# A change to a kernel

A Trainium2 kernel in raw Bass for eight cores. Each change is traced through the code before it is run; then its result is given, and at the end why.

## The inputs

From the reference program:

~~~python
D_MODEL = 2048
BATCH = 32
SEQ = 256
DEPTH = 1
DEC_BATCH = 8
DEC_SEQ = 1024
PAST_LEN = 256
GRID_W = 64
HEAD_DIM = 128
N_HEADS_TOTAL = D_MODEL // HEAD_DIM
N_HEADS_A = N_HEADS_TOTAL // 2
N_HEADS_B = N_HEADS_TOTAL - N_HEADS_A
N_KV_B = max(1, N_HEADS_B // 4)
MIX_WIDTH = N_HEADS_TOTAL * HEAD_DIM
WIN_H = 8
WIN_W = 16
D_FF = 5632
ROPE_THETA = 10000.0
EPS = 1e-6
Q_BLOCK = 128
NEG_INF = -1e30
A_WIDTH = N_HEADS_A * HEAD_DIM
B_Q_WIDTH = N_HEADS_B * HEAD_DIM
B_KV_WIDTH = N_KV_B * HEAD_DIM
IN_COLS = 3 * A_WIDTH + B_Q_WIDTH + 2 * B_KV_WIDTH
kernel_name = "hybrid_natten_gqa_dit_step"
def setup_inputs(seed: int = 0) -> dict:
    key = jax.random.key(seed)
    ks = jax.random.split(key, 24)
    f32 = jnp.float32
    nrm = lambda k, s, sc: jax.random.normal(k, s, f32) * sc
    return {
        "x_prompt": nrm(ks[0], (BATCH, SEQ, D_MODEL), 1.0),
        "x_sample": nrm(ks[1], (DEC_BATCH, DEC_SEQ, D_MODEL), 1.0),
        "c": nrm(ks[2], (DEC_BATCH, D_MODEL), 1.0),
        "cache_a_k": nrm(ks[3], (DEC_BATCH, DEPTH, N_HEADS_A, PAST_LEN, HEAD_DIM), 1.0),
        "cache_a_v": nrm(ks[4], (DEC_BATCH, DEPTH, N_HEADS_A, PAST_LEN, HEAD_DIM), 1.0),
        "cache_b_k": nrm(ks[5], (DEC_BATCH, DEPTH, N_KV_B, PAST_LEN, HEAD_DIM), 1.0),
        "cache_b_v": nrm(ks[6], (DEC_BATCH, DEPTH, N_KV_B, PAST_LEN, HEAD_DIM), 1.0),
        "c_ctx": nrm(ks[7], (D_MODEL,), 1.0),
        "w_mod": nrm(ks[8], (DEPTH, D_MODEL, 6 * D_MODEL), D_MODEL ** -0.5),
        "b_mod": nrm(ks[9], (DEPTH, 6 * D_MODEL), 0.01),
        "g_attn_pre": 1.0 + nrm(ks[10], (DEPTH, D_MODEL), 0.01),
        "g_attn_post": 1.0 + nrm(ks[11], (DEPTH, D_MODEL), 0.01),
        "g_ffn_pre": 1.0 + nrm(ks[12], (DEPTH, D_MODEL), 0.01),
        "g_ffn_post": 1.0 + nrm(ks[13], (DEPTH, D_MODEL), 0.01),
        "w_in": nrm(ks[14], (DEPTH, D_MODEL, IN_COLS), D_MODEL ** -0.5),
        "rpb": nrm(ks[15], (DEPTH, N_HEADS_A, 2 * WIN_H - 1, 2 * WIN_W - 1), 0.1),
        "g_qnorm": 1.0 + nrm(ks[16], (DEPTH, HEAD_DIM), 0.01),
        "g_knorm": 1.0 + nrm(ks[17], (DEPTH, HEAD_DIM), 0.01),
        "w_out": nrm(ks[18], (DEPTH, MIX_WIDTH, D_MODEL), MIX_WIDTH ** -0.5),
        "w_up": nrm(ks[19], (DEPTH, D_MODEL, 2 * D_FF), D_MODEL ** -0.5),
        "conv_w": nrm(ks[20], (DEPTH, 3, 2 * D_FF), 3 ** -0.5),
        "conv_b": nrm(ks[21], (DEPTH, 2 * D_FF), 0.01),
        "w_down": nrm(ks[22], (DEPTH, D_FF, D_MODEL), D_FF ** -0.5),
    }
~~~

## The kernel

This version passes the check below. Parts that the changes do not touch are left out, as marked.

~~~python
import numpy as np
from contextlib import ExitStack
import concourse.bass as bass
import concourse.mybir as mybir
from concourse.bass_utils import run_bass_kernel_spmd
F32 = mybir.dt.float32
BF16 = mybir.dt.bfloat16
AF = mybir.ActivationFunctionType
ALU = mybir.AluOpType
AX = mybir.AxisListType
D = 2048
T = 1024
NT = 8
DFF = 5632
EPS = 1e-6
SCALE = 128 ** -0.5
NEG = -30000.0
# ... lines 18 to 24 stand in the diff
        self.eng = eng
        self.fn = fn
        self.deps = []
        self.signal = False
        self.sem = None
        self.val = 0
        self.dma = dma
class Sched:
# ... lines 33 to 35 left out
        self.banks = {}
# ... lines 37 to 79 left out
    def add(self, eng, fn, outs, ins, rk=(), wk=(), dma_sem=None):
        op = Op(eng, fn, dma_sem is not None)
# ... lines 82 to 88 left out
        if op.dma:
            p = self.dma_prev.get(dma_sem)
# ... lines 91 to 93 left out
            c = self.dma_cnt.get(dma_sem, 0) + 16
            self.dma_cnt[dma_sem] = c
            op.sem = dma_sem
            op.val = c
        rd, wr = set(rk), set(wk)
        for lst, dst in ((ins, rd), (outs, wr)):
# ... lines 100 to 112 left out
        ch = ("d", dma_sem) if op.dma else eng
# ... lines 114 to 136 left out
    def emit_block(self, block, sems, dma_sems):
        for eng in COMPUTE:
            c = 0
            for op in self.streams[eng]:
                if not op.dma:
# ... lines 142 to 144 left out
                    op.sem = eng
        S = self
        def run(eng, e):
            known = {}
            for op in S.streams[eng]:
                need = {}
                for d in op.deps:
                    key = ("d", d.sem) if d.dma else ("c", d.sem)
# ... lines 153 to 159 left out
                if op.dma:
                    ins.then_inc(dma_sems[op.sem], 16)
# ... lines 162 to 181 left out
H_AT, OT_AT, W_AT = 0, 32, (64, 80, 96)
B_AT, A_AT = 112, 144
WX_AT, E_AT = 112, 128
S_AT = 172
def build_program(stop_after=None):
    nc = bass.Bass("TRN2", target_bir_lowering=False)
    def din(name, shape):
        DRAM.add(name)
        return nc.dram_tensor(name, list(shape), F32, kind="ExternalInput")
    def dout(name, shape):
        DRAM.add(name)
        return nc.dram_tensor(name, list(shape), F32, kind="ExternalOutput")
# ... lines 194 to 197 left out
    cbk = din("cbk", (2, 256, 128)).ap()
    cbv = din("cbv", (2, 256, 128)).ap()
    w_mod = din("w_mod", (D, 6 * D)).ap()
# ... lines 201 to 207 stand in the diff
    w_up = din("w_up", (D, 2 * DFF)).ap()
    conv_w = din("conv_w", (3, 2 * DFF)).ap()
# ... lines 210 to 212 left out
    ropeR_d = din("ropeR", (128, 2, 8, 32)).ap()
    ropeK_d = din("ropeK", (128, 2, 32)).ap()
    mask_d = din("maskrev", (64, 64)).ap()
    yg = [dout("yp", (T, D)).ap(), dout("ys", (T, D)).ap()]
# ... lines 217 to 222 left out
    S = Sched()
    dsem_keys = []
    def op(eng, method, **kw):
        outs = [kw[k] for k in OUT_KEYS if isinstance(kw.get(k), bass.AP)]
        ins = [kw[k] for k in IN_KEYS if isinstance(kw.get(k), bass.AP)]
        return S.add(eng, lambda e, m=method, kw=kw: CALL[m](e, kw), outs, ins)
    def dma(eng, out, in_, sem, rk=(), wk=()):
# ... lines 230 to 235 stand in the diff
            return es.enter_context(nc.sbuf_tensor(name, list(shape), dt))
        M = sb("M", (128, 200 * 512), BF16)
        identf = sb("identf", (128, 128), F32)
# ... lines 239 to 251 stand in the diff
        PSB = PS[:, :].bitcast(BF16)
        def mb(at, n):
            o = int(at * 512)
            return M[:, o:o + n]
        def mf(at, n):
            o = int(at * 512)
            return M[:, o:o + 2 * n].bitcast(F32)
        ropeR = mf(138, 512).rearrange("p (z t d) -> p z t d", z=2, t=8)
        def bank(b, n=512):
            return PS[:, b * 512:b * 512 + n]
        def bankb(b, n=1024):
            return PSB[:, b * 1024:b * 1024 + n]
# ... lines 264 to 270 stand in the diff
        def mm(out, lhsT, rhs, start, stop, **kw):
# ... lines 272 to 279 left out
        def wadd(name, parts, shape, at, need=()):
            at_of[name] = len(plan)
            plan.append((name, parts, shape, at, need))
# ... lines 283 to 297 left out
        def mark(t):
            tokens.add(t)
            w_pump()
        def w_get(name):
            i = at_of[name]
            assert i < state["issued"], ("not loaded yet", name)
            a, b = plan[i][2]
            return mb(plan[i][3], a * b).rearrange("p (a b) -> p a b", a=a)
# ... lines 306 to 308 left out
        w_mod3 = w_mod.rearrange("(c p) n -> p c n", p=128)
        w_in3 = w_in.rearrange("(c p) n -> p c n", p=128)
        w_out3 = w_out.rearrange("(c p) n -> p c n", p=128)
# ... lines 312 to 314 left out
        IN_COL = {"qA0": 0, "qA1": 512, "kA0": 1024, "kA1": 1536, "vA0": 2048, "vA1": 2560, "qB0": 3072, "qB1": 3584, "kvB": 4096}
        rot = [0]
# ... lines 317 to 357 stand in the diff
        dma("sp", stg0[0:16, :, :], cond.ap().rearrange("r (c p) -> c r p", p=128), "c1")
        for i, (g_d, g_t) in enumerate(((g_qn, gq_bc), (g_kn, gk_bc))):
# ... lines 360 to 366 left out
        condT = mf(192, 32)
        op("dve", "tensor_copy", out=condT, in_=PS[:, 0:32])
# ... lines 369 to 375 stand in the diff
        GSEL = {1: 0, 2: 1, 4: 2, 5: 3}
        mod_home = {}
        def mod_begin(v, at, sem):
            mod_home[v] = (mf(at, 512), mf(at + 2, 512))
            mv, gg = mod_home[v]
# ... lines 381 to 387 stand in the diff
            for cc in range(4):
                for j in range(4):
                    mm(PS[32 * j:32 * j + 32, b * 512:(b + 1) * 512], scT[:, 4 * cq + cc, :], W[:, cc, j * 512:(j + 1) * 512],
                       cc == 0, cc == 3, tile_position=(0, 32 * j))
            w_done(nm)
            op("dve", "tensor_tensor", out=mv, in0=bank(b), in1=mv, op=ALU.add)
            if cq == 3:
                if v in (1, 4):
                    op("dve", "scalar_tensor_tensor", out=mv, in0=mv, scalar=1.0, in1=gg, op0=ALU.add, op1=ALU.mult)
                elif v in (2, 5):
                    op("dve", "tensor_tensor", out=mv, in0=mv, in1=gg, op=ALU.mult)
                if v in (2, 5):
                    vi = 0 if v == 2 else 1
                    for j in range(4):
# ... lines 402 to 412 stand in the diff
            return G
        hT = mb(H_AT, 16384).rearrange("p (c t) -> p c t", c=16)
# ... lines 415 to 420 left out
        def put_raw(t, xn, b0, b1):
# ... lines 422 to 424 left out
            for hf, bb in ((0, b0), (1, b1)):
# ... lines 426 to 429 left out
                else:
                    op("dve", "tensor_copy", out=dst, in_=src)
        def modulate(g, vi, t0, t1):
# ... lines 433 to 444 stand in the diff
                    rs = rstd(ss, 1, 1.0 / D)
                    op("dve", "tensor_scalar", out=xn, in0=xt, scalar1=rs, scalar2=None, op0=ALU.mult)
                if pend is not None:
# ... lines 448 to 469 stand in the diff
        class Side:
            def __init__(self, gen, total):
                self.gen = gen
                self.total = total
                self.t = 0.0
                self.live = True
            def step(self):
                try:
                    self.t += next(self.gen)
                except StopIteration:
                    self.live = False
                return self.live
            def finish(self):
                while self.step():
                    pass
        def corun(main, main_total, side, share=1.0):
            t = 0.0
            t0 = side.t
            want = (side.total - side.t) * share / main_total
            for c in main:
                t += c
                while side.live and side.t - t0 < t * want:
                    if not side.step():
                        break
        def run_all(gen):
            for _ in gen:
                pass
# ... lines 497 to 499 left out
        def views_B():
            return (mb(B_AT, 8192).rearrange("p (h t) -> p h t", h=8), mb(B_AT + 16, 2560).rearrange("p (h t) -> p h t", h=2),
# ... lines 502 to 513 stand in the diff
            else:
                qv, kv, vv = views_B()
            if nm[:2] == "qA" or (nm[:2] == "kA" and g == 1):
                for hh in range(4):
                    for tb in range(2):
                        b = nbank()
# ... lines 520 to 525 stand in the diff
                                op("dve", "tensor_scalar", out=qv[:, hh, tb * 512:(tb + 1) * 512].rearrange("p (r q) -> p r q", q=64),
                                   in0=bank(b).rearrange("p (r q) -> p r q", q=64)[:, :, ::-1], scalar1=SCALE, scalar2=None, op0=ALU.mult)
                            else:
                                op("dve", "tensor_scalar", out=qv[:, hh, tb * 512:(tb + 1) * 512], in0=bank(b), scalar1=SCALE,
                                   scalar2=None, op0=ALU.mult)
# ... lines 531 to 536 stand in the diff
                    icnt[0] += 1
                    ic = icnt[0]
# ... lines 539 to 569 stand in the diff
                if g == 0:
                    op("act", "copy", out=stg, in_=bank(b))
# ... lines 572 to 576 left out
            else:
# ... lines 578 to 600 left out
                if g == 1:
# ... lines 602 to 609 left out
                    for bb in range(2):
                        op("dve", "tensor_tensor", out=o5[:, :, :, bb, :], in0=s5[:, :, :, bb, :], in1=q5[:, :, :, bb, :],
# ... lines 612 to 627 stand in the diff
            pend.append(go)
        def cache_A(half, at, b):
            qv, kv, vv = views_A()
            for ch in range(2):
                dma("pool", vv[:, ch, :, :], cav[4 * half:4 * half + 4, ch * 128:(ch + 1) * 128, :].rearrange("h s d -> s h d"), "cv%d" % ch)
                st = mb(at + ch, 512).rearrange("p (h d) -> p h d", h=4)
                dma("pool", st, cak[4 * half:4 * half + 4, ch * 128:(ch + 1) * 128, :].rearrange("h s d -> s h d"), "ck%d" % ch)
            def go():
                for ch in range(2):
                    st = mb(at + ch, 512)
                    for h in range(4):
# ... lines 639 to 665 stand in the diff
            op("dve", "memset", ap=TM[0:64, :, 8:10, :], constant=NEG)
            op("dve", "memset", ap=TM[64:128, :, 0:1, :], constant=NEG)
            op("dve", "memset", ap=TM[64:128, :, 9:10, :], constant=NEG)
        def attn_A1(heads, half, ready):
# ... lines 670 to 770 left out
        def attn_B(g, sbanks, ozb, ready):
# ... lines 772 to 782 left out
            for i in range(ns + LAG):
                if i < ns:
# ... lines 785 to 787 left out
                    n = u["n"]
# ... lines 789 to 795 stand in the diff
                    u = units[ui]
# ... lines 797 to 804 left out
                    if cs[-1] == last:
                        r = rz[ui % 2][:, 0:n]
                        if g == 0:
                            op("act", "activation", out=r, in_=bank(zb)[:, 0:n], func=AF.Ln)
                            op("act", "activation", out=r, in_=r, func=AF.Exp, scale=-1.0)
                        else:
# ... lines 811 to 881 stand in the diff
            ready = lambda h, qdone=qdone: qdone[0] > h
            sA = Side((attn_A1 if g else attn_A0)(range(4), 1, ready), 52.0 if g else 12.0)
            t = 0.0
            for c in q1():
# ... lines 886 to 888 left out
                while sA.live and sA.t < lim - 1.5 and k < 3:
# ... lines 890 to 898 stand in the diff
            x_t = [mf(160 + 8 * i, 2048) for i in range(2)]
            xn_t = [mb(176 + 4 * i, 2048) for i in range(2)]
            junk = mb(192, 512)
# ... lines 902 to 905 left out
            def out_mm(t, j):
                W = w_get("out%d_%d" % (g, j))
# ... lines 908 to 927 left out
            for t in range(6):
                for j in range(4):
                    out_mm(t, j)
# ... lines 931 to 938 stand in the diff
                for t in (6, 7):
# ... lines 940 to 972 left out
            for qd in range(4):
                for (c0, ncz) in EG:
                    nm = "up%d_%d_%d" % (g, qd, c0)
                    W = w_get(nm)
# ... lines 977 to 998 left out
                    w_done(nm)
# ... lines 1000 to 1014 stand in the diff
                    return order[(dn[0] - 1) % len(order)]
                def down_mm(t, W, b, ks):
                    for k in ks:
                        mm(bank(b), gT[:, k, t * 128:(t + 1) * 128], W[:, k, :], k == 0, k == 10)
                def down_ev(t, j, b, ss=None):
                    f = f_t[t][:, j * 512:(j + 1) * 512]
                    if qd == 0:
                        op("act", "copy", out=f, in_=bank(b))
# ... lines 1023 to 1030 stand in the diff
                        bs = {}
                        pre = min(len(order), NT) if j == 0 else 0
# ... lines 1033 to 1035 left out
                        for t in range(NT):
                            if t < pre:
                                down_mm(t, W, bs[t], (10,))
# ... lines 1039 to 1075 stand in the diff
            S.emit_block(block, sems, dsems)
    return nc
# ... lines 1078 to 1092 left out
    half = 64
# ... lines 1094 to 1101 left out
    cs = np.clip(col - 8, 0, 48)
    valid = (col[None, :] >= cs[:, None]) & (col[None, :] < cs[:, None] + 16)
    mask = np.where(valid, 0.0, NEG).astype(np.float32)[::-1].copy()
    return R, K, mask, np.eye(128, dtype=np.float32)
def _rows(v):
    out = np.zeros((128, 512), np.float32)
# ... lines 1108 to 1113 stand in the diff
           conv_w, conv_b, w_down, _stop_after=None):
    f = lambda a: np.ascontiguousarray(np.asarray(a, dtype=np.float32))
# ... lines 1116 to 1121 left out
    bm = f(b_mod)[0]
    shared = {
# ... lines 1124 to 1130 stand in the diff
    in_maps = []
    for i in range(8):
# ... lines 1133 to 1147 left out
        outs.append(np.concatenate([R[i][n] for i in range(8)], axis=0)[:, None])
    return tuple(np.ascontiguousarray(o, dtype=np.float32) for o in outs)
~~~

## The check

Each version is built for the chip and then run in the instruction-level simulator with its race detector on. The run must end, and the outputs must be finite and agree with the reference within bounds. A version can fail by a data race, a semaphore race, a deadlock, NaN or inf, wrong values, a read of memory that it has not written, or a refusal by the build. The simulator fills memory that was never written with NaN and refuses most reads of bytes that still belong to an earlier tile.

## Change 1, to the kernel above

~~~diff
--- before.py
+++ after.py
@@ -18,7 +18,7 @@
 COMPUTE = ("pe", "act", "dve", "pool")
 IN_KEYS = ("in_", "in0", "in1", "lhsT", "rhs", "identity", "bias", "scale", "scalar", "scalar1", "scalar2")
 OUT_KEYS = ("out", "accum_out", "ap")
-CELL = {"M": 256, "stats": 4, "modcols": 128}
+CELL = {"M": 256, "stats": 4, "fstat": 16, "negB": 4, "modcols": 128}
 class Op:
     __slots__ = ("eng", "fn", "deps", "signal", "sem", "val", "dma")
     def __init__(self, eng, fn, dma):
@@ -201,7 +201,7 @@
     bmodr = din("bmodr", (6, 128, 512)).ap()
     gmodr = din("gmodr", (4, 128, 512)).ap()
     w_in = din("w_in", (D, 4608)).ap()
-    rpbpad = din("rpbpad", (1, 120 * 31 + 128))
+    rpbt = din("rpbt", (64, 8, 960)).ap()
     g_qn = din("g_qnorm", (1, 128))
     g_kn = din("g_knorm", (1, 128))
     w_out = din("w_out", (D, D)).ap()
@@ -230,6 +230,10 @@
         if sem not in dsem_keys:
             dsem_keys.append(sem)
         return S.add(eng, lambda e, o=out, i=in_: e.dma_start(out=o, in_=i), [out], [in_], rk, wk, dma_sem=sem)
+    def dma_add(out, in_, sem, rk=(), wk=()):
+        if sem not in dsem_keys:
+            dsem_keys.append(sem)
+        return S.add("pool", lambda e, o=out, i=in_: e.dma_start(out=o, in_=i, accum_op=ALU.add), [out], [in_], rk, wk, dma_sem=sem)
     with ExitStack() as es:
         es.enter_context(nc.allow_non_contiguous_dma(reason="small strided param loads"))
         def sb(name, shape, dt):
@@ -239,13 +243,14 @@
         identb = sb("identb", (128, 128), BF16)
         modcols = sb("modcols", (128, 4, 2, 16), F32)
         taps = sb("taps", (128, 4, 88), F32)
-        stats = sb("stats", (128, 256), F32)
+        stats = sb("stats", (128, 224), F32)
         epst = sb("epst", (128, 1), F32)
+        fstat = sb("fstat", (128, 32), F32)
         gq_bc = sb("gq_bc", (128, 128), F32)
         gk_bc = sb("gk_bc", (128, 128), F32)
         maskb = sb("maskb", (128, 64), BF16)
         onesb = sb("onesb", (128, 128), BF16)
-        negB = sb("negB", (128, 2), F32)
+        negB = sb("negB", (128, 4), F32)
         scT = sb("scT", (128, 16, 32), BF16)
         ropeK = sb("ropeK_s", (128, 2, 32), F32)
         PS = es.enter_context(nc.psum_tensor("PS", [128, 4096], F32))
@@ -264,7 +269,7 @@
         stat_i = [0]
         def newstat(n=1):
             i = stat_i[0]
-            if i + n > 256:
+            if i + n > 224:
                 i = 0
             stat_i[0] = i + n
             return stats[:, i:i + n]
@@ -317,41 +322,63 @@
         def slot():
             rot[0] += 1
             return W_AT[(rot[0] - 1) % 3]
-        def add_mod(v, cq, at=None):
-            wadd("m%d_%d" % (v, cq), [(w_mod3[:, 4 * cq:4 * cq + 4, v * D:(v + 1) * D], 0, 2048)], (4, 2048), slot() if at is None else at,
-                 ("E0",) if at is not None else ())
+        def add_mod(v, cq, at=None, need=()):
+            wadd("m%d_%d" % (v, cq), [(w_mod3[:, 4 * cq:4 * cq + 4, v * D:(v + 1) * D], 0, 2048)], (4, 2048), slot() if at is None else at, need)
         def add_in(g, nm):
             c0 = IN_COL[nm]
             wadd("in%d%s" % (g, nm), [(w_in3[:, :, c0:c0 + 512], 0, 512)], (16, 512), slot())
+        GROUPS = (1, 0)
         for v in (1, 0):
             for cq in range(4):
                 add_mod(v, cq)
         ORDER = ("qA0", "kA0", "vA0", "kvB", "qB0", "qB1", "kA1", "vA1", "qA1")
-        MODS = [(2, 0), (2, 1), (2, 2), (2, 3), (3, 0), (3, 1), (3, 2), (3, 3)]
-        for g in range(2):
-            for n, nm in enumerate(ORDER):
+        MODS = {"qA0": [], "kA0": [(2, 0)], "vA0": [(2, 1), (2, 2), (2, 3)], "kvB": [(3, 0)], "qB0": [(3, 1)], "qB1": [(3, 2)], "kA1": [(3, 3)],
+                "vA1": [(4, 0)], "qA1": [(4, 1)]}
+        MOD_AT = {(2, 0): 32, (2, 1): 48, (2, 2): 112}
+        early = [("in", "qA0"), ("in", "kA0"), ("m", (2, 0)), ("in", "vA0"), ("m", (2, 1)), ("m", (2, 2)), ("m", (2, 3))]
+        for g in GROUPS:
+            out_at = [0, 0, 0, WX_AT]
+            if g == GROUPS[0]:
+                for kind, what in early:
+                    if kind == "in":
+                        add_in(g, what)
+                    else:
+                        add_mod(*what, MOD_AT.get(what), ("S",) if what == (2, 0) else ())
+            for nm in ORDER[3 if g == GROUPS[0] else 0:]:
                 add_in(g, nm)
-                if g == 0 and n < 8:
-                    add_mod(*MODS[n])
-            for j in range(4):
-                wadd("out%d_%d" % (g, j), [(w_out3[:, :, j * 512:(j + 1) * 512], 0, 512)], (16, 512), slot() if j < 3 else WX_AT,
-                     () if j < 3 else ("X%d" % g,))
-            if g == 0:
-                for cq in range(4):
-                    add_mod(4, cq, E_AT)
+                if g == GROUPS[0]:
+                    for m in MODS[nm]:
+                        add_mod(*m)
+            s0 = [slot() for _ in range(3)]
+            if g == GROUPS[0]:
+                homes = (s0[0], s0[2], s0[1], WX_AT)
+            else:
+                homes = (s0[0], s0[1], s0[2], WX_AT)
+            def add_out(j):
+                wadd("out%d_%d" % (g, j), [(w_out3[:, :, j * 512:(j + 1) * 512], 0, 512)], (16, 512), homes[j], ("X%d" % g,) if j == 3 else ())
+            add_out(0)
+            if g != GROUPS[0]:
+                add_out(1)
+            add_out(3)
+            if g == GROUPS[0]:
+                add_mod(4, 2, E_AT, ("X%d" % g,))
+                add_out(1)
+            add_out(2)
+            if g == GROUPS[0]:
+                add_mod(4, 3, E_AT)
             for qd in range(4):
                 for (c0, ncz) in EG:
                     i0 = 11 * qd + c0
                     first = qd == 0 and c0 == 0
                     wadd("up%d_%d_%d" % (g, qd, c0), [(w_up3[:, :, i0 * 128:(i0 + ncz) * 128], 0, ncz * 128),
                                                       (w_up3[:, :, DFF + i0 * 128:DFF + (i0 + ncz) * 128], 256, 256 + ncz * 128)],
-                         (16, 512), E_AT if first else slot(), ("E%d" % g,) if first else ())
+                         (16, 512), E_AT if first else slot(), ("X%d" % g,) if first else ())
                 for j in range(4):
-                    at4 = g == 1 and qd == 3 and j == 3
+                    at4 = g == GROUPS[1] and qd == 3 and j == 3
                     wadd("dn%d_%d_%d" % (g, qd, j), [(w_dn3[:, 11 * qd:11 * qd + 11, j * 512:(j + 1) * 512], 0, 512)], (11, 512),
-                         H_AT if at4 else slot(), ("H1",) if at4 else ())
-                    if g == 0 and qd == 0:
-                        add_mod(5, j)
+                         H_AT if at4 else slot(), ("HL",) if at4 else ())
+                    if g == GROUPS[0] and j == 0:
+                        add_mod(5, qd)
         w_pump()
         dma("sp", identf[:], ident_d, "c0")
         stg0 = mf(190, 256).rearrange("p (r q) -> p r q", r=2)
@@ -369,7 +396,7 @@
         op("act", "activation", out=scT[:, :, 0:2].rearrange("p c r -> p r c"), in_=condT.rearrange("p (r c) -> p r c", r=2),
            func=AF.Silu)
         op("act", "mul", out=gq_bc[:], in_=gq_bc[:], mul=SCALE)
-        mqk = newstat(2)
+        mqk = negB[:, 2:4]
         op("dve", "tensor_reduce", out=mqk[:, 0:1], in_=gq_bc[:], axis=AX.X, op=ALU.max, apply_absolute_value=True)
         op("dve", "tensor_reduce", out=mqk[:, 1:2], in_=gk_bc[:], axis=AX.X, op=ALU.max, apply_absolute_value=True)
         op("dve", "tensor_scalar", out=negB[:, 0:1], in0=mqk[:, 0:1], scalar1=mqk[:, 1:2], scalar2=-128.0, op0=ALU.mult, op1=ALU.mult)
@@ -381,7 +408,7 @@
             dma("sp", mv, bmodr[v], "bm%d" % sem)
             if v in GSEL:
                 dma("sp", gg, gmodr[GSEL[v]], "gm%d" % sem)
-        def mod_block(v, cq, b):
+        def mod_block(v, cq, b, later=None):
             nm = "m%d_%d" % (v, cq)
             W = w_get(nm)
             mv, gg = mod_home[v]
@@ -402,11 +429,16 @@
                         dma("sp", modrows.ap()[vi, :, j * 512:(j + 1) * 512], mv[32 * j:32 * j + 2, :], "mr%d" % j,
                             wk=[("modrows", vi, j)])
                 else:
-                    vi = {1: 0, 0: 1, 4: 2, 3: 3}[v]
-                    for k in range(4):
-                        op("pe", "transpose", out=bank(b)[:, k * 128:(k + 1) * 128], in_=mv[:, k * 128:(k + 1) * 128], identity=identf[:])
-                    src = bank(b).rearrange("p (k j r) -> p r j k", k=4, j=4)[:, 0:2, :, :]
-                    op("dve", "tensor_copy", out=modcols[:, vi, :, :].rearrange("p g (j k) -> p g j k", j=4), in_=src)
+                    def columns(tb):
+                        vi = {1: 0, 0: 1, 4: 2, 3: 3}[v]
+                        for k in range(4):
+                            op("pe", "transpose", out=bank(tb)[:, k * 128:(k + 1) * 128], in_=mv[:, k * 128:(k + 1) * 128], identity=identf[:])
+                        src = bank(tb).rearrange("p (k j r) -> p r j k", k=4, j=4)[:, 0:2, :, :]
+                        op("dve", "tensor_copy", out=modcols[:, vi, :, :].rearrange("p g (j k) -> p g j k", j=4), in_=src)
+                    if later is None:
+                        columns(b)
+                    else:
+                        later.append(columns)
         def load_gate(vi, g, at, sem):
             G = mf(at, 2048)
             dma("sp", G, bass.AP(modrows, (vi * 2 + g) * D, [[0, 128], [1, D]]), sem, rk=[("modrows", vi, j) for j in range(4)])
@@ -433,12 +465,12 @@
             for c in range(16):
                 op("dve", "tensor_scalar", out=hT[:, c, t0:t1], in0=hT[:, c, t0:t1], scalar1=modcols[:, vi, g, c:c + 1],
                    scalar2=modcols[:, vi + 1, g, c:c + 1], op0=ALU.mult, op1=ALU.add)
-        def norm1(g, x_at, xn_at, tb):
+        def norm1(g, x_at, xn_ats, tb):
             pend = None
             for t in range(NT + 1):
                 if t < NT:
                     xt = mf(x_at + 8 * (t % 2), 2048)
-                    xn = mb(xn_at + 4 * (t % 2), 2048)
+                    xn = mb(xn_ats[t % 2], 2048)
                     dma("sp", xt, xg[g][t * 128:(t + 1) * 128, :], "x%d" % (t % 2))
                     ss = newstat()
                     op("act", "activation", out=xn, in_=xt, func=AF.Square, accum_out=ss)
@@ -448,22 +480,19 @@
                     put_raw(t - 1, pend, *tb[(t - 1) % len(tb)])
                 pend = xn
                 yield 1.0
-        def final(g, G, x_at, junk, pre=None):
-            f_of = f_tiles()
+        def final(g, G, f_of, ss_of):
             for t in range(NT):
-                yield from final_tile(g, t, G, mf(x_at + 8 * (t % 2), 2048), junk, f_of[t])
-        def final_tile(g, t, G, x2, junk, f, ss4=None):
-            dma("sp", x2, yg[g][t * 128:(t + 1) * 128, :], "x%d" % (t % 2), rk=[("y", g, t)])
+                yield from final_tile(g, t, G, f_of[t], ss_of[t], 1)
+        def final_tile(g, t, G, f, ss4, parts):
             ss = newstat()
-            if ss4 is None:
-                op("act", "activation", out=junk, in_=f, func=AF.Square, accum_out=ss)
-            else:
-                op("dve", "tensor_reduce", out=ss, in_=ss4, axis=AX.X, op=ALU.add)
+            op("dve", "tensor_reduce", out=ss, in_=ss4, axis=AX.X, op=ALU.add)
             rs = rstd(ss, 1, 1.0 / D)
             yield 1.0
-            op("dve", "scalar_tensor_tensor", out=f, in0=f, scalar=rs, in1=G, op0=ALU.mult, op1=ALU.mult)
-            op("dve", "tensor_tensor", out=f, in0=f, in1=x2, op=ALU.add)
-            dma("sp", yg[g][t * 128:(t + 1) * 128, :], f, "yo%d" % (t % 2), wk=[("y", g, t)])
+            w = D // parts
+            for k in range(parts):
+                cs = slice(k * w, (k + 1) * w)
+                op("dve", "scalar_tensor_tensor", out=f[:, cs], in0=f[:, cs], scalar=rs, in1=G[:, cs], op0=ALU.mult, op1=ALU.mult)
+                dma_add(yg[g][t * 128:(t + 1) * 128, cs], f[:, cs], "yo%d" % ((t * parts + k) % 4), rk=[("y", g, t)], wk=[("y", g, t, k)])
             yield 1.0
         def f_tiles():
             return [mf(OT_AT + 8 * t, 2048) if t < 4 else mf(112 + 8 * (t - 4), 2048) for t in range(NT)]
@@ -502,12 +531,28 @@
                     mb(B_AT + 21, 2560).rearrange("p (c h d) -> p c h d", c=10, h=2))
         dcnt = [0]
         icnt = [0]
-        def dense_in(g, nm, dbanks, tbanks, mod=None):
+        LAG = 2
+        pend = []
+        def flush(banks):
+            while pend:
+                pend.pop(0)(banks[len(pend) % len(banks)])
+        def dense_in(g, nm, dbanks, tbanks=None, mods=()):
             W = w_get("in%d%s" % (g, nm))
-            pend = []
+            mods = list(mods)
+            nmods = len(mods)
             def nbank():
                 dcnt[0] += 1
                 return dbanks[dcnt[0] % len(dbanks)]
+            def mid():
+                if len(pend) >= LAG:
+                    if tbanks is not None:
+                        pend.pop(0)(tbanks[icnt[0] % len(tbanks)])
+                    else:
+                        pend.pop(0)(dbanks[(dcnt[0] + 1) % len(dbanks)])
+            def mod_at(n):
+                while mods and n >= 8 * (nmods - len(mods) + 1) // nmods:
+                    v, cq = mods.pop(0)
+                    mod_block(v, cq, nbank(), pend)
             if nm[1] == "A":
                 half = int(nm[2])
                 qv, kv, vv = views_A()
@@ -520,6 +565,7 @@
                         for c in range(16):
                             mm(bank(b), W[:, c, hh * 128:(hh + 1) * 128], hT[:, c, tb * 512:(tb + 1) * 512], c == 0, c == 15)
                             if c == 7:
+                                mid()
                                 yield 1.75
                         if nm[0] == "q":
                             if g == 1:
@@ -531,6 +577,7 @@
                         else:
                             op("act", "copy", out=kv[:, hh, 256 + tb * 512:256 + (tb + 1) * 512], in_=bank(b))
                         yield 1.75
+                        mod_at(2 * hh + tb + 1)
             else:
                 for t in range(NT):
                     b = nbank()
@@ -539,31 +586,24 @@
                     for c in range(16):
                         mm(bank(b), hT[:, c, t * 128:(t + 1) * 128], W[:, c, :], c == 0, c == 15)
                         if c == 7:
+                            mid()
                             yield 1.75
-                    evict_tok(g, nm, t, b, ic, qv, kv, vv, pend, tbanks)
-                    while len(pend) > 1:
-                        pend.pop(0)()
+                    evict_tok(g, nm, t, b, ic, qv, kv, vv)
                     yield 1.75
-                while pend:
-                    pend.pop(0)()
+                    mod_at(t + 1)
             w_done("in%d%s" % (g, nm))
-            if mod is not None:
-                mod_block(mod[0], mod[1], 3)
-            yield 0.5
-        def evict_tok(g, nm, t, b, ic, qv, kv, vv, pend, tbanks):
+            yield 0.1
+        def evict_tok(g, nm, t, b, ic, qv, kv, vv):
             sq_b, s0 = t // 2, (t % 2) * 128
-            if g == 0:
-                k3 = ic % 3
-                stg, tmpb, sq = mf(S_AT + 2 * k3, 512), mb(S_AT + 6 + k3, 512), mf(S_AT + 9 + 2 * (ic % 2), 512)
-            else:
-                k3 = ic % 2
-                stg, tmpb, sq = mf(140 + 2 * k3, 512), mb(194 + k3, 512), mf(196 + 2 * k3, 512)
+            at = OT_AT + 16 if g else 186 if nm in ("kA0", "vA0") else S_AT
+            k3 = ic % 3
+            stg, tmpb, sq = mf(at + 2 * k3, 512), mb(at + 6 + k3, 512), mf(at + 9 + 2 * (ic % 2), 512)
             if nm[:2] == "kA":
                 h0 = 4 * int(nm[2])
                 op("act", "copy", out=stg, in_=bank(b))
                 dma("sp", sak[sq_b, h0:h0 + 4, s0:s0 + 128, :].rearrange("h s d -> s h d"), stg.rearrange("p (h d) -> p h d", h=4), "st%d" % k3)
                 op("dve", "tensor_copy", out=tmpb, in_=stg)
-                trs(g, tmpb, 4, kv[:, :, 256 + t * 128:256 + (t + 1) * 128], ic, pend, tbanks)
+                trs(g, tmpb, 4, kv[:, :, 256 + t * 128:256 + (t + 1) * 128], ic)
             elif nm[:2] == "vA":
                 h0 = 4 * int(nm[2])
                 vdst = vv[:, 2 + t, :, :]
@@ -612,16 +652,15 @@
                            op=ALU.subtract if bb == 0 else ALU.add)
                 if isq:
                     hq = 4 * int(nm[2])
-                    trs(g, tmpb, 4, qv[:, hq:hq + 4, t * 128:(t + 1) * 128], ic, pend, tbanks)
+                    trs(g, tmpb, 4, qv[:, hq:hq + 4, t * 128:(t + 1) * 128], ic)
                 else:
-                    trs(g, tmpb, 2, kv[:, :, 256 + t * 128:256 + (t + 1) * 128], ic, pend, tbanks)
-        def trs(g, src, nh, dst, ic, pend, tbanks):
-            tb = tbanks[ic % len(tbanks)]
-            def go():
+                    trs(g, tmpb, 2, kv[:, :, 256 + t * 128:256 + (t + 1) * 128], ic)
+        def trs(g, src, nh, dst, ic):
+            def go(tb):
                 for i in range(nh):
                     tr(bankb(tb)[:, i * 128:(i + 1) * 128], src[:, i * 128:(i + 1) * 128])
                 s3 = bankb(tb)[:, 0:nh * 128].rearrange("p (h t) -> p h t", h=nh)
-                if g == 0 and ic % 2:
+                if g == 1 or ic % 2:
                     op("act", "copy", out=dst, in_=s3)
                 else:
                     op("dve", "tensor_copy", out=dst, in_=s3)
@@ -639,27 +678,40 @@
                         tr(bankb(b)[:, h * 256 + ch * 128:h * 256 + (ch + 1) * 128], st[:, h * 128:(h + 1) * 128])
                 op("act", "copy", out=kv[:, :, 0:256], in_=bankb(b).rearrange("p (h t) -> p h t", h=4))
             return go
-        def cache_B(at, b):
+        def cache_B(at, nat, b):
             qv, kv, vv = views_B()
             for ch in range(2):
-                dma("pool", vv[:, ch, :, :], cbv[:, ch * 128:(ch + 1) * 128, :].rearrange("h s d -> s h d"), "cv%d" % ch)
+                dma("pool", vv[:, ch, :, :], cbv[:, ch * 128:(ch + 1) * 128, :].rearrange("h s d -> s h d"), "bv%d" % ch)
                 st = mb(at + ch * 0.5, 256).rearrange("p (h d) -> p h d", h=2)
-                dma("pool", st, cbk[:, ch * 128:(ch + 1) * 128, :].rearrange("h s d -> s h d"), "ck%d" % ch)
+                dma("pool", st, cbk[:, ch * 128:(ch + 1) * 128, :].rearrange("h s d -> s h d"), "bk%d" % ch)
             def go():
+                kn = newstat(4)
                 for ch in range(2):
                     st = mb(at + ch * 0.5, 256)
                     for h in range(2):
                         tr(bankb(b)[:, h * 256 + ch * 128:h * 256 + (ch + 1) * 128], st[:, h * 128:(h + 1) * 128])
+                        op("act", "activation", out=mb(nat, 128), in_=st[:, h * 128:(h + 1) * 128], func=AF.Square,
+                           accum_out=kn[:, 2 * ch + h:2 * ch + h + 1])
                 op("act", "copy", out=kv[:, :, 0:256], in_=bankb(b)[:, 0:512].rearrange("p (h t) -> p h t", h=2))
+                wide, mx = mf(nat + 0.25, 128), newstat()
+                op("dve", "tensor_reduce", out=mx, in_=kn, axis=AX.X, op=ALU.max)
+                op("dve", "tensor_copy", out=wide, in_=mx.to_broadcast([128, 128]))
+                op("pe", "transpose", out=bank(b)[:, 0:128], in_=wide, identity=identf[:])
+                nb, ln = newstat(), newstat()
+                op("dve", "tensor_reduce", out=nb, in_=bank(b)[:, 0:128], axis=AX.X, op=ALU.max)
+                op("act", "activation", out=ln, in_=nb, func=AF.Ln, bias=epst[:, 0:1], scale=128.0)
+                op("act", "activation", out=nb, in_=ln, func=AF.Exp, scale=0.5)
+                op("dve", "tensor_scalar", out=nb, in0=nb, scalar1=negB[:, 2:3], scalar2=-1.0, op0=ALU.mult, op1=ALU.mult)
+                op("dve", "tensor_tensor", out=negB[:, 1:2], in0=nb, in1=negB[:, 0:1], op=ALU.min)
             return go
         TB = mb(S_AT, 4096).rearrange("p (h m k) -> p h m k", h=4, m=16)
         TM = mb(S_AT + 8, 2560).rearrange("p (h m k) -> p h m k", h=4, m=10)
-        def bias_tables(half):
+        def bias_load(half):
             op("dve", "memset", ap=TB[:, :, :, :], constant=0.0)
-            for h in range(4):
-                for i in range(2):
-                    dma("pool", TB[i * 64:(i + 1) * 64, h, i:i + 15, :],
-                        bass.AP(rpbpad, 64 - 48 + (4 * half + h) * 15 * 31, [[1, 64], [31, 15], [1, 64]]), "tb%d" % (2 * h + i))
+            for i in range(2):
+                dma("pool", mb(S_AT, 4096).rearrange("p (h a) -> p h a", h=4)[i * 64:(i + 1) * 64, :, i * 64:i * 64 + 960],
+                    rpbt[:, 4 * half:4 * half + 4, :], "tb%d" % i)
+        def bias_mask():
             TB3 = mb(S_AT, 4096).rearrange("p (a k) -> p a k", k=64)
             op("dve", "tensor_tensor", out=TB3, in0=TB3, in1=maskb[:, :].unsqueeze(1).to_broadcast([128, 64, 64]), op=ALU.add)
             op("dve", "tensor_copy", out=TM[:, :, :, :], in_=TB[:, :, 3:13, :])
@@ -789,7 +841,7 @@
                     for a, c in enumerate(steps[i][1]):
                         mm(bank(b)[:, a * n:(a + 1) * n], kv[:, u["h"] // 4, u["chunks"][c][0]:u["chunks"][c][0] + 128],
                            qv[:, u["h"], u["q0"]:u["q0"] + n], True, True)
-                    op("act", "activation", out=PTc[i % 4], in_=bank(b), func=AF.Exp, bias=negB[:, 0:1], scale=1.0)
+                    op("act", "activation", out=PTc[i % 4], in_=bank(b), func=AF.Exp, bias=negB[:, g:g + 1], scale=1.0)
                     yield 0.22
                 if i >= LAG:
                     ui, cs = steps[i - LAG]
@@ -811,71 +863,80 @@
                             op("dve", "reciprocal", out=r, in_=bank(zb)[:, 0:n])
                         op("dve", "tensor_tensor", out=OT[:, 8 + u["h"], u["q0"]:u["q0"] + n], in0=bank(ob)[:, 0:n], in1=r, op=ALU.mult)
                     yield 0.44
+        g = GROUPS[0]
         mod_begin(1, 160, 0)
         mod_begin(0, 164, 1)
-        n1 = Side(norm1(0, 172, 112, [(4, 5), (6, 7)]), 9.0)
+        n1 = Side(norm1(g, 144, (112, 116), [(4, 5), (6, 7)]), 9.0)
         for v in (1, 0):
             for cq in range(4):
                 n1.step()
                 mod_block(v, cq, 2 + cq % 2)
         n1.finish()
-        modulate(0, 0, 0, 1024)
-        tst = mf(188, 512).rearrange("p (j q) -> p j q", j=4)
+        modulate(g, 0, 0, 1024)
+        tst = mf(192, 512).rearrange("p (j q) -> p j q", j=4)
         dma("sp", tst[0:88, 0:3, :], conv_w.rearrange("j (c p) -> c j p", p=128), "c4")
         dma("sp", tst[0:88, 3:4, :], conv_b.rearrange("j (c p) -> c j p", p=128), "c5")
-        for j in range(4):
-            op("pe", "transpose", out=PS[:, 512 + j * 88:512 + (j + 1) * 88], in_=tst[0:88, j, :], identity=identf[0:88, 0:88])
-        op("dve", "tensor_copy", out=taps[:, :, :], in_=PS[:, 512:512 + 352].rearrange("p (j c) -> p j c", j=4))
         dma("pool", maskb[0:64, :], mask_d, "c6")
         dma("pool", maskb[64:128, :], mask_d, "c7")
         dma("sp", ropeK[:], ropeK_d, "c9")
-        for g in range(2):
+        dma("sp", ropeR, ropeR_d, "c8")
+        cgoA = cache_A(0, 194, 0)
+        cgoB = cache_B(198, 196, 1)
+        bias_load(0)
+        mark("S")
+        for g in GROUPS:
             x_d, y_d = xg[g], yg[g]
-            if g == 0:
-                mod_begin(2, 138, 0)
-                mod_begin(3, 196, 1)
-                mods = iter(MODS)
-                nxt = lambda: next(mods)
-                for nm in ("qA0", "kA0", "vA0"):
-                    run_all(dense_in(0, nm, (4, 5, 6, 7), (0, 1), nxt()))
-                mod = {nm: m for nm, m in zip(ORDER, MODS)}
-                sA = Side(attn_A0(range(4), 0, lambda h: True), 12.0)
-                for k, nm in enumerate(("kvB", "qB0", "qB1")):
-                    corun(dense_in(0, nm, (6, 7), (1,), mod[nm]), 28.5, sA, 1.0 / (3 - k))
-                sA.finish()
-                sB = Side(attn_B(0, (0, 1), ((4, 5),), lambda h: True), 28.0)
-                for k, nm in enumerate(("kA1", "vA1")):
-                    corun(dense_in(0, nm, (6, 7), (2,), mod[nm]), 28.5, sB, 1.0 / (2 - k))
-                sB.finish()
+            first = g == GROUPS[0]
+            mods = MODS if first else {nm: () for nm in ORDER}
+            if first:
+                mod_begin(2, 186, 0)
             else:
-                G2 = load_gate(1, 0, 176, "gt")
-                sF = Side(final(0, G2, 184, mb(172, 2048)), 16.0)
-                for k, nm in enumerate(("qA0", "kA0", "vA0")):
-                    corun(dense_in(1, nm, (4, 5, 6, 7), (0, 1)), 28.5, sF, 1.0 / (3 - k))
+                G2 = load_gate(1, GROUPS[0], 172, "gt")
+                sF = Side(final(GROUPS[0], G2, f_tiles(), fss), 16.0)
+            for k, nm in enumerate(("qA0", "kA0", "vA0")):
+                gen = dense_in(g, nm, (4, 5, 6, 7), (0, 1), mods[nm])
+                if first:
+                    run_all(gen)
+                else:
+                    corun(gen, 28.5, sF, 1.0 / (3 - k))
+                if first and k == 0:
+                    for j in range(4):
+                        op("pe", "transpose", out=PS[:, 512 + j * 88:512 + (j + 1) * 88], in_=tst[0:88, j, :], identity=identf[0:88, 0:88])
+                    op("dve", "tensor_copy", out=taps[:, :, :], in_=PS[:, 512:512 + 352].rearrange("p (j c) -> p j c", j=4))
+                if first and k == 1:
+                    cgoA()
+                    cgoB()
+                    bias_mask()
+            if not first:
                 sF.finish()
-                dma("sp", ropeR, ropeR_d, "c8")
-                cgo = cache_A(0, 194, 4)
-                bias_tables(0)
-                cgo()
-                cgo = cache_B(198, 4)
-                sA = Side(attn_A1(range(4), 0, lambda h: True), 32 * 1.5 + 4)
-                cgo()
-                for k, nm in enumerate(("kvB", "qB0", "qB1")):
-                    corun(dense_in(1, nm, (6, 7), (4,)), 28.5, sA, 1.0 / (3 - k))
-                sA.finish()
-                cgo = cache_A(1, 194, 5)
-                bias_tables(1)
-                sB = Side(attn_B(1, (0, 1), ((2, 3), (4, 5)), lambda h: True), 106.0)
-                for k, nm in enumerate(("kA1", "vA1")):
-                    corun(dense_in(1, nm, (6, 7), (2,)), 28.5, sB, 1.0 / (2 - k))
-                    if k == 0:
-                        cgo()
-                sB.finish()
+            flush((0, 1))
+            if first:
+                mod_begin(3, OT_AT + 14, 1)
+            sA = Side((attn_A1 if g else attn_A0)(range(4), 0, lambda h: True), 32 * 1.5 + 4 if g else 12.0)
+            for k, nm in enumerate(("kvB", "qB0", "qB1")):
+                corun(dense_in(g, nm, (6, 7), None, mods[nm]), 28.5, sA, 1.0 / (3 - k))
+                if first and k == 0:
+                    mod_begin(4, 196, 0)
+            sA.finish()
+            flush((6, 7))
+            if g:
+                cgo = cache_A(1, 194, 7)
+                bias_load(1)
+                sB = Side(attn_B(g, (0, 1), ((2, 3), (4, 5)), lambda h: True), 106.0)
+            else:
+                sB = Side(attn_B(g, (0, 1), ((4, 5), (2, 3)), lambda h: True), 28.0)
+            for k, nm in enumerate(("kA1", "vA1")):
+                corun(dense_in(g, nm, (6, 7), None, mods[nm]), 28.5, sB, 1.0 / (2 - k))
+                if k == 0 and g:
+                    cgo()
+                    bias_mask()
+            sB.finish()
+            flush((6, 7))
             mark("X%d" % g)
             qdone = [0]
             def q1(g=g, qdone=qdone):
                 n = 0
-                for c in dense_in(g, "qA1", (6, 7), (1,)):
+                for c in dense_in(g, "qA1", (6, 7), None, mods["qA1"]):
                     n += 1
                     qdone[0] = n // 4
                     yield c
@@ -890,9 +951,6 @@
                     sA.step()
                     k += 1
             qdone[0] = 99
-            mark("E%d" % g)
-            if g == 0:
-                mod_begin(4, 196, 0)
             sA.finish()
             G1 = load_gate(0, g, 184, "gt")
             o_t = [mf(144 + 8 * i, 2048) for i in range(2)]
@@ -931,8 +989,8 @@
                     if j == 2 and t > 0:
                         put_raw(t - 1, xn_t[(t - 1) % 2], 6, 7)
                 chain(t)
-                if g == 0 and t < 4:
-                    mod_block(4, t, 5)
+                if first and t in (0, 2):
+                    mod_block(4, 2 + t // 2, 5)
                 if t == 5:
                     modulate(g, 2, 0, 512)
             for j in range(4):
@@ -1000,15 +1058,18 @@
                 last = qd == 3
                 b_last = 4 * ((ecnt[0] - 1) % 2)
                 order = [4 - b_last + k for k in range(4)] + [b_last + k for k in range(4)]
-                if g == 0 and last:
-                    side = Side(norm1(1, 184, 176, [(6, 7)]), 9.0)
+                if first and last:
+                    side = Side(norm1(GROUPS[1], 184, (180, 166), [(6, 7)]), 9.0)
                     order = [b for b in order if b < 6]
-                if g == 0 and qd == 0:
-                    mod_begin(5, 168, 0)
+                if first:
                     order = [b for b in order if b != 3]
-                if g == 1 and last:
-                    mark("H1")
-                    G2 = load_gate(1, 1, 168, "gt")
+                    if qd == 0:
+                        mod_begin(5, 168, 0)
+                if not first and last:
+                    mark("HL")
+                    G2 = load_gate(1, g, 168, "gt")
+                if last:
+                    fss = {t: fstat[:, 4 * t:4 * t + 4] for t in range(NT)}
                 dn = [0]
                 def nb():
                     dn[0] += 1
@@ -1023,8 +1084,8 @@
                     else:
                         op("dve", "tensor_tensor", out=f, in0=bank(b), in1=f, op=ALU.add)
                     if ss is not None:
-                        op("act", "activation", out=mb(176, 512), in_=f, func=AF.Square, accum_out=ss[:, j:j + 1])
-                if not (g == 1 and last):
+                        op("act", "activation", out=mb(179, 512) if not first else mb(170, 512), in_=f, func=AF.Square, accum_out=ss[:, j:j + 1])
+                if first or not last:
                     for j in range(4):
                         nm = "dn%d_%d_%d" % (g, qd, j)
                         W = w_get(nm)
@@ -1039,37 +1100,35 @@
                             else:
                                 bs[t] = nb()
                                 down_mm(t, W, bs[t], range(11))
-                            down_ev(t, j, bs[t])
+                            down_ev(t, j, bs[t], fss[t] if last else None)
                             if side is not None and (j * 8 + t) % 3 == 2:
                                 side.step()
                         w_done(nm)
-                        if g == 0 and qd == 0:
-                            mod_block(5, j, 3)
+                        if first and j == 0:
+                            mod_block(5, qd, 3)
                     if side is not None:
                         side.finish()
                         side = None
-                        modulate(1, 0, 0, 1024)
+                        modulate(GROUPS[1], 0, 0, 1024)
                 else:
-                    Ws = [w_get("dn1_3_%d" % j) for j in range(3)]
                     for t0 in (0, 2, 4, 6, 7):
                         ts = (t0, t0 + 1) if t0 < 6 else (t0,)
-                        sss = {t: newstat(4) for t in ts}
                         bs = {}
                         if t0 == 0:
                             for j in range(3):
                                 for t in ts:
                                     bs[t, j] = nb()
-                                    down_mm(t, w_get("dn1_3_%d" % j), bs[t, j], range(10))
+                                    down_mm(t, w_get("dn%d_3_%d" % (g, j)), bs[t, j], range(10))
                         for j in range(4):
                             for t in ts:
                                 if (t, j) in bs:
-                                    down_mm(t, w_get("dn1_3_%d" % j), bs[t, j], (10,))
+                                    down_mm(t, w_get("dn%d_3_%d" % (g, j)), bs[t, j], (10,))
                                 else:
                                     bs[t, j] = nb()
-                                    down_mm(t, w_get("dn1_3_%d" % j), bs[t, j], range(11))
-                                down_ev(t, j, bs[t, j], sss[t])
+                                    down_mm(t, w_get("dn%d_3_%d" % (g, j)), bs[t, j], range(11))
+                                down_ev(t, j, bs[t, j], fss[t])
                         for t in ts:
-                            run_all(final_tile(1, t, G2, mf(184 + 8 * (t % 2), 2048), None, f_t[t], sss[t]))
+                            run_all(final_tile(g, t, G2, f_t[t], fss[t], 2))
         sems = {e: es.enter_context(nc.semaphore("s_" + e)) for e in COMPUTE}
         dsems = {k: es.enter_context(nc.semaphore("d_" + k)) for k in dsem_keys}
         with nc.Block() as block:
@@ -1108,6 +1167,10 @@
     for j in range(4):
         out[32 * j:32 * j + 2] = v[j * 512:(j + 1) * 512]
     return out
+def _bias_rows(rpb):
+    flat = np.pad(rpb.reshape(-1), 64)
+    p, h, m, k = np.ogrid[0:64, 0:8, 0:15, 0:64]
+    return np.ascontiguousarray(flat[16 + h * 465 + m * 31 + p + k].reshape(64, 8, 960))
 _PROG = {}
 def kernel(x_prompt, x_sample, c, cache_a_k, cache_a_v, cache_b_k, cache_b_v, c_ctx, w_mod, b_mod,
            g_attn_pre, g_attn_post, g_ffn_pre, g_ffn_post, w_in, rpb, g_qnorm, g_knorm, w_out, w_up,
@@ -1124,7 +1187,7 @@
         "w_mod": f(w_mod)[0], "bmodr": np.stack([_rows(bm[v * D:(v + 1) * D]) for v in range(6)]),
         "gmodr": np.stack([_rows(f(a)[0]) for a in (g_attn_pre, g_attn_post, g_ffn_pre, g_ffn_post)]),
         "w_in": f(w_in)[0],
-        "rpbpad": np.pad(f(rpb).reshape(-1), 64)[None, :].copy(), "g_qnorm": f(g_qnorm), "g_knorm": f(g_knorm),
+        "rpbt": _bias_rows(f(rpb)), "g_qnorm": f(g_qnorm), "g_knorm": f(g_knorm),
         "w_out": f(w_out)[0], "w_up": f(w_up)[0], "conv_w": f(conv_w)[0], "conv_b": f(conv_b), "w_down": f(w_down)[0],
         "ident": ident, "ropeR": R, "ropeK": K, "maskrev": mask,
     }
~~~

### Trace

1. Hunks in order.
 - `CELL` gains `fstat` and `negB`; `rpbpad` becomes `rpbt`; `dma_add` is an accumulating Pool DMA.
 - `stats` shrinks to 224 columns, `fstat` (32) is new, `negB` grows to 4.
 - The load plan runs `GROUPS = (1, 0)`, with mod weights at 32, 48, 112 and `E_AT`, and tokens S, X, HL.
 - `mqk` moves into `negB[:, 2:4]`; `mod_block` can defer `columns`.
 - `norm1` takes two `xn` places; `final_tile` adds into DRAM instead of reloading x.
 - `dense_in` and `trs` share one `pend`; the `evict_tok` staging moves.
 - `cache_B` computes a bound for group 1; the bias tables split into load and mask.
 - The main loop is rewritten; mod 4 spreads over vA1, qA1 and the out phase; mod 5 goes one block per `qd`; the last `norm1` uses `(180, 166)`; `down_ev` writes squares at 170 or 179.

2. SBUF space. One unit of `M` is 512 bf16, 1024 bytes; `M` is 204800 bytes. The others, small ones padded to 32: 512+256+512+1408+896+32+128+512+512+128+256+32+1024+256 = 6464. The total is 211264 against about 208 KiB (the Trainium skill's SBUF page: 224 KiB less 16 of scratch). It fits, about 1,500 bytes spare.

3. Plan slots. Eight mod blocks take rotations 0 to 7. Then qA0 is at 96, kA0 at 64, vA0 at 80, m2_3 at 96 after qA0, kvB at 64, m3_0 at 80 after vA0. m2_0 waits for "S" and goes to 32..48, m2_1 to 48..64, m2_2 to 112..128. The first norm's `xn` (112..120) is finished before `mark("S")`. At the end of the first group m4_0, qA1, m4_1 hold the slots of s0[0], s0[1], s0[2]. `homes` gives out1 the slot s0[2], which m4_1 frees before qA1 ends. No cycle is visible in the printed plan; `w_pump` is left out.

4. Is staging at 48..61 live beside attention output? OT head h is at 32+2h. `attn_A1` half 0 writes 32..40. kvB, qB0 and qB1 stage at 48..61, and `flush((6, 7))` comes before `attn_B` is traced, which writes 48..64. The mod 3 home 46..48 is head 7, written only in half 1, after the flush that runs `columns`. These are disjoint in time.

5. `cache_B`: keys at 198..199, junk at 196, `wide` at 196.25..196.75. `mod_begin(4, 196, 0)` comes after kvB and after `cgoB()`. `negB[:, 2:3]` is written by the reduce before that. Group 0 reads `negB[:, 0:1]`, group 1 `negB[:, 1:2]`, both written. `_bias_rows`: offset 16 = 64-48, 465 = 15*31, as in the old access pattern.

6. `dma_add`: issued from Pool, which the DMA page requires for accumulation. The skill warns that another access of the same bytes must be ordered by semaphore. It reads key `("y", g, t)`, so it depends on the earlier writer of that tile, and two parts cover disjoint columns. This closes so far as the key handling in `add` is printed.

7. Mod 5 home. `mod_begin(5, 168, 0)` at `qd == 0` gives `mod_home[v] = (mf(at, 512), mf(at + 2, 512))`. 512 fp32 are two units, so `mv` is 168..170 and `gg` 170..172. Formerly all four blocks ran inside qd 0. Now `if first and j == 0: mod_block(5, qd, 3)` puts the last one in qd 3, so `mv` must hold the partial sum and `gg` the gain until then. Who writes 168..172 in qd 3 before that call?

8. First writer: `down_ev(..., fss[t] if last else None)`. For the first group the Square output is `mb(170, 512)`, units 170..171, the first 256 fp32 columns of `gg`. It runs for t=0..7 at j=0, all traced before `mod_block(5, 3, 3)`. That block then does `mv = mv * gg` with `gg` holding pairs of bf16 squares on all 128 partitions.

9. Second writer: `norm1(GROUPS[1], 184, (180, 166), ...)`. `mb(166, 2048)` covers 166..170, so its upper half is exactly `mv`. The side steps when `(j * 8 + t) % 3 == 2`: counts 2, 5, 8. Count 2 is token tile 0 at 180; count 5 is tile 1 at 166, still j=0. So `mv` (bias plus three partial blocks) is replaced by normalised activations before the fourth block is added. Address dependencies order these operations, so no race comes from it; the contents are simply lost.

10. The reverse direction. Tile 1's `xn` is transposed by `put_raw(t - 1, pend, ...)` in the next step, count 8, which is j=1, t=0. `mod_block(5, 3, 3)` lies between. It writes `mv` on all 128 partitions: an add of the bank, then the product with `gg`. Columns 0..255 of `mv` are `xn` elements 1024..1535. Each product is an fp32 whose low 16 bits are rounded mantissa bits, and `xn` reads them as a bf16.

11. Are those halves finite? A bf16 with its eight exponent bits all one is inf or NaN; mantissa bits hit this about once in 256. There are 256 columns by 128 partitions, 32768 low halves, so about 128 such values. The fp32 significands of `mv` come from two bf16 halves, and squares supply the other factor, so products fill the low bits. `put_raw` transposes them into PSUM, the source of its copy into `hT`.

12. The gate G2 of the sample group is wrong too: `modrows` gets a product of overwritten `mv` and `gg`. That alone would give finite wrong values. Whether up-phase scratch also uses 168..172 is on lines left out.

13. Weighing. Steps 8 to 10 follow from printed addresses and trace order and hold on every schedule. The wrong gate alone would point to wrong values, but the fp32 product read back as bf16 puts NaN or inf into the `xn` of token tile 1 of group 0. The forecast is a failure by NaN or inf, with plain wrong values as the alternative.

Verdict before the run: it produces NaN or inf (chance of passing: 4 in 100).

### Result

The version produced NaN or inf.

~~~text
NonfiniteError: PS has 127 nan elements, 0.096893310546875%
~~~

## Trying a fix

Steps 8 to 11 found it: 127 NaN out of 131072 elements of `PS` is one bf16 bank of 128 by 1024, near step 11's estimate of 128. `mod_begin(5, 168, 0)` needs four units that qd 3's squares and `xn` avoid; printed code leaves 176..180.

~~~diff
--- before.py
+++ after.py
@@ -1065,5 +1065,5 @@
                     order = [b for b in order if b != 3]
                     if qd == 0:
-                        mod_begin(5, 168, 0)
+                        mod_begin(5, 176, 0)
                 if not first and last:
                     mark("HL")
~~~

With `mv` at 176..178 and `gg` at 178..180, the squares at 170..171, `xn` at 180..184 and 166..170 and `xt` at 184..200 are all disjoint from them until the fourth block. No space is added. The risk is up-phase scratch on left-out lines, which may cover 176..180 between the blocks and would give wrong values; that the change keeps `norm1` and the first group's squares off those units speaks against it. Chance of passing: 77 in 100.

The patched version passed the check.

The run confirms that moving the pair to 176..180 removes the fault, and that up-phase scratch on left-out lines does not spoil the result there; the patched version was not run on a chip. The patch cures the fault by giving the sum its own bytes and gives up no part of the change. By the printed writers 172..176 is clear as well.

## Why change 1 failed

The rule comes from the code: a home must stay unwritten by others until its last reader, since address order keeps operations apart but not contents. Before the change the four blocks of vector 5 all ran in `qd` 0, ahead of the last `norm1`, whose `xn` lay at 176..184, and the first group took no squares there. The overwrites are in program data, so a chip would compute from the same bytes and be harmed (not run).

The trace in hindsight. The forecast was right, and by the real cause. Steps 7 to 11 decided it and hold. Step 3 rests in part on the omitted `w_pump`, step 6 on the omitted key handling, and step 10 on `put_raw`, whose body is mostly omitted. The patched version settles that the plan, the space total, the staging places and the accumulating DMA pass the check. The wrong gate of step 12 has the same cause, and moving the home removes it too. The open point in step 12 about up-phase scratch is settled only for the new home at 176..180: the run passed with the sum kept there across the up phases. For 168..172 it stays open.

To carry over. When a change spreads the blocks of one accumulation over later phases of a kernel with hand-placed buffers, list every write to its home from its first load to its last reader, in units, including junk outputs and the scratch of side work moved in the same change. Check the reverse too: a late block must not write bytes that the side work has still to read.
